# A change to a kernel

A Trainium2 kernel in Tile. Each change is traced through the code before it is run; then its result is given, and at the end why.

## The inputs

From the reference program:

~~~python
D_MODEL = 2048
BATCH = 1
SEQ = 512
DEPTH = 2
HEAD_DIM = 128
N_HEADS_A = D_MODEL // HEAD_DIM
N_KV_A = 4
ROT_DIM = HEAD_DIM // 4
IDX_HEADS = 16
IDX_DIM = 64
IDX_ROT = IDX_DIM // 4
TOPK_MAX = 256
N_HEADS_B = D_MODEL // HEAD_DIM
N_KV_B = 4
BLOCK_Q = 128
PLE_DIM = 256
ROPE_THETA = 500000.0
LN_EPS = 1e-5
N_A_LAYERS = DEPTH // 2
N_B_LAYERS = DEPTH - N_A_LAYERS
ALPHA = (2.0 * DEPTH) ** 0.25
BETA = (8.0 * DEPTH) ** -0.25
WIDTH_A = N_HEADS_A * HEAD_DIM
KVW_A = N_KV_A * HEAD_DIM
SPLITS_A = tuple(int(c) for c in np.cumsum([WIDTH_A, KVW_A, KVW_A, WIDTH_A, IDX_HEADS * IDX_DIM, IDX_DIM]))
COLS_A = WIDTH_A + 2 * KVW_A + WIDTH_A + IDX_HEADS * IDX_DIM + IDX_DIM + IDX_HEADS
WIDTH_B = N_HEADS_B * HEAD_DIM
KVW_B = N_KV_B * HEAD_DIM
kernel_name = "yoco_dsa_stickbreaking_deepnorm_ple"
_drawn_inputs = setup_inputs
def setup_inputs(seed: int = 0) -> dict:
    key = jax.random.key(seed)
    ks = jax.random.split(key, 12)
    nrm = jax.random.normal
    x = nrm(ks[0], (BATCH, SEQ, D_MODEL), jnp.float32)
    p = nrm(ks[1], (DEPTH, BATCH, SEQ, PLE_DIM), jnp.float32)
    positions = jnp.broadcast_to(jnp.arange(SEQ, dtype=jnp.int32)[None, :], (BATCH, SEQ))
    w_in_a = nrm(ks[2], (N_A_LAYERS, D_MODEL, COLS_A), jnp.float32) * D_MODEL ** -0.5
    w_o_a = nrm(ks[3], (N_A_LAYERS, WIDTH_A, D_MODEL), jnp.float32) * (WIDTH_A ** -0.5 * BETA)
    w_kv_b = nrm(ks[4], (D_MODEL, 2 * KVW_B), jnp.float32) * D_MODEL ** -0.5
    w_in_b = nrm(ks[5], (N_B_LAYERS, D_MODEL, 2 * WIDTH_B), jnp.float32) * D_MODEL ** -0.5
    w_o_b = nrm(ks[6], (N_B_LAYERS, WIDTH_B, D_MODEL), jnp.float32) * (WIDTH_B ** -0.5 * BETA)
    ln_g = 1.0 + 0.02 * nrm(ks[7], (DEPTH, D_MODEL), jnp.float32)
    ln_b = 0.02 * nrm(ks[8], (DEPTH, D_MODEL), jnp.float32)
    w_ple = nrm(ks[9], (DEPTH, PLE_DIM, D_MODEL), jnp.float32) * PLE_DIM ** -0.5
    w_ple_gate = nrm(ks[10], (DEPTH, D_MODEL, D_MODEL), jnp.float32) * D_MODEL ** -0.5
    return {"x": x, "p": p, "positions": positions, "w_in_a": w_in_a, "w_o_a": w_o_a,
            "w_kv_b": w_kv_b, "w_in_b": w_in_b, "w_o_b": w_o_b, "ln_g": ln_g, "ln_b": ln_b,
            "w_ple": w_ple, "w_ple_gate": w_ple_gate}
def setup_inputs(seed=0):
    import zlib
    import numpy as np
    out = dict(_drawn_inputs(seed))
    spreads = {}
    factors = {}
    for name, (base, spread) in spreads.items():
        noise = np.random.default_rng([zlib.crc32(name.encode()), seed]).standard_normal(out[name].shape)
        drawn = base * np.exp(spread * noise) if base else spread * noise
        out[name] = __import__('jax').numpy.asarray(drawn.astype(out[name].dtype))
    for name, factor in factors.items():
        out[name] = (out[name] * factor).astype(out[name].dtype)
    return out
~~~

## The kernel

This version passes the check below. Parts that the changes do not touch are left out, as marked.

~~~python
import math
from collections import deque
from contextlib import ExitStack
import concourse.bass as bass
import concourse.tile as tile
from concourse import mybir
from concourse._compat import with_exitstack
from concourse.masks import make_identity
F32 = mybir.dt.float32
F32R = mybir.dt.float32r
I32 = mybir.dt.int32
AF = mybir.ActivationFunctionType
ALU = mybir.AluOpType
PSUM = bass.MemoryType.PSUM
DRAM = bass.MemoryType.DRAM
T = 512
H = T // 2
D = 2048
NK = D // 128
NSEL = 128
# ... lines 21 to 25 left out
C_Q, C_K, C_V, C_G, C_IQ, C_IK = 0, 2048, 2560, 3072, 5120, 6144
# ... lines 27 to 33 left out
for _ in range(3):
# ... lines 35 to 37 left out
def run(gen):
    for _ in gen:
        pass
def steps(gen, n):
    for _ in range(n):
        next(gen, None)
# ... lines 44 to 46 left out
    for i, _ in enumerate(main, 1):
# ... lines 48 to 75 left out
):
# ... lines 77 to 101 left out
    top = ctx.enter_context(tc.tile_pool(name="top", bufs=1))
    ctx.enter_context(tc.tile_pool(name="edge", bufs=1, side="right")).tile([128, 24], F32, name="edge")
    dram = ctx.enter_context(tc.tile_pool(name="dram", bufs=1, space=DRAM))
    psum = ctx.enter_context(tc.tile_pool(name="psum", bufs=1, space=PSUM))
# ... lines 106 to 108 left out
        return psum.tile([128, 512], F32, name=name, tag=f"bank{(i + shift[0]) % 8}")
    def split(hi, lo, src, eng=dve):
# ... lines 111 to 123 left out
    F = [top.tile([128, 4, T], F32, name=f"f{c}") for c in range(4)]
# ... lines 125 to 128 left out
    for _ in range(8):
# ... lines 130 to 132 left out
    units = []
    def add_job(src, c0, n=512, nk=NK, strassen=False):
# ... lines 135 to 149 left out
    def next_raw():
        while sent[0] < len(units) and len(raws) < (6 if homes and sent[0] in kv_units else 2 if sent[0] == 3 else 4 if 5 < sent[0] < 24 else 3):
# ... lines 152 to 157 left out
                raw = top.tile([128, 2, 512], F32, name="raw", tag="raw", bufs=3)
            unit = units[sent[0]]
            if len(unit) == 1:
                _, k, n = unit[0].shape
# ... lines 162 to 166 left out
            else:
                src, a, b, c0, n = unit
# ... lines 169 to 190 left out
    class Ahead:
        def __init__(self, items, n):
            self.items, self.n, self.waiting, self.rest = items, n, deque(), 0
        def prime(self):
            while len(self.waiting) < self.n:
                it = next(self.items, None)
                if it is None:
                    break
                self.waiting.append(it)
            return self
        def __next__(self):
            self.prime()
            if self.rest:
                self.rest -= 1
                return self.waiting.popleft()
            it = next(self.items, None)
            if it is not None:
                self.waiting.append(it)
            return self.waiting.popleft()
    class Fed:
        def __init__(self, ahead):
            self.items, self.waiting = ahead.items, ahead.waiting
# ... lines 213 to 218 left out
        def __next__(self):
            return self.waiting.popleft()
    def weight_parts():
        return tuple(top.tile([128, 512], F32R, name=n, tag=n, bufs=3) for n in ("wh", "wl"))
# ... lines 223 to 239 left out
    def first_items():
        def stream(k2):
# ... lines 242 to 248 left out
            if k2 in (2, 3):
                half = slice(64 * (k2 - 2), 64 * (k2 - 1))
# ... lines 251 to 259 left out
        for k2 in range(NK // 2):
            for c in range(2):
# ... lines 262 to 264 left out
                for a in range(2):
                    wh, wl = weight_parts()
                    if k2 == c == 0:
                        cuts = ((NSEL, T), (0, H), (H, T)) if a == 0 else ((0, T),) * 2
                        for n, (lo, hi) in enumerate(cuts):
                            parts, src = (plain(8 * a), x) if n == 0 else ((wh, wl), raw)
# ... lines 271 to 295 left out
    def gemm_w(items, get, banks, n=512, order=range(NK)):
# ... lines 297 to 336 left out
    def paced(fn, *args):
        was, pinned[0] = pinned[0], True
        fn(*args)
        pinned[0] = was
# ... lines 341 to 346 left out
    def pumped_at(gen, when):
        for i, _ in enumerate(gen):
            if bg and i in when:
                one()
            yield
    def pumped(gen, every=1):
        for i, _ in enumerate(gen):
# ... lines 354 to 359 left out
    def strassen_items(widths, wp, places=None):
        units = [n for n in widths for _ in range(NK // 2)]
# ... lines 362 to 381 left out
                wh = top.tile([128, 512], F32R, name="wh", tag="wh", bufs=3)
# ... lines 383 to 393 left out
    def added_items(src, columns, places, wp, sent_ahead):
# ... lines 395 to 410 left out
        for u in range(n):
# ... lines 412 to 416 left out
            for j in range(2):
                wh = top.tile([128, 512], F32R, name="wh", tag="wh", bufs=3)
# ... lines 419 to 422 left out
                cut = slice(j * 128, (j + 1) * 128)
# ... lines 424 to 428 left out
    def kv_items(room, first, later, third=None):
# ... lines 430 to 434 left out
        def parts(src):
# ... lines 436 to 445 left out
            split(*pair, src)
# ... lines 447 to 451 left out
        for _ in range(2 if third is None else 0):
# ... lines 453 to 455 left out
        for k in range(8):
            raw = next_raw()
            s3 = temp()
            dve.tensor_tensor(s3, raw[:, 0], raw[:, 1], ALU.subtract)
            yield parts(raw[:, 0])
            yield parts(s3)
        def sums():
# ... lines 463 to 466 left out
            dve.tensor_tensor(s2, s1, r0[:, 0], ALU.subtract)
            dve.tensor_tensor(s4, r1[:, 0], s2, ALU.subtract)
# ... lines 469 to 471 left out
        for k in range(8):
            three = ready
            for n, src in enumerate(three):
                if n == 2 and k < 7:
                    ready = sums()
                yield parts(src)
    def gemm_quarters(items, products):
        for k in range(NK // 2):
            for get, outs in products:
                pinned[0] = True
                w = next(items)
                pinned[0] = False
                h, l = get(k)
                for j, out in enumerate(outs):
                    s = slice(j * 128, (j + 1) * 128)
                    mm3(out, (h[:, s], l[:, s]), w, k == 0, k == NK // 2 - 1)
                    yield
    def product_banks(first):
        return [bank((first + i) % 8, f"m{i}").rearrange("p (j t) -> p j t", j=2) for i in range(7)]
    def gemm_s(items, C3, M):
        rows = M[0].shape[1]
        for k in range(NK // 2):
            b11, t1 = ((XH[k][:, s], XL[k][:, s]) for s in (slice(0, H), slice(H, T)))
            if C3[k][0].shape[1] == 4:
                t1 = tuple(part[:, 3] for part in C3[k])
            b21, b22 = ((XH[k + 8][:, s], XL[k + 8][:, s]) for s in (slice(0, H), slice(H, T)))
            t2, t3, t4 = ((C3[k][0][:, i], C3[k][1][:, i]) for i in range(3))
            for j in range(rows):
                pinned[0] = True
                a11, a22, a12, s1, s2, s3, s4 = next(items)
                pinned[0] = False
                terms = ((a11, b11), (a12, b21), (s2, t2), (s3, t3), (s1, t1), (s4, b22), (a22, t4))
                for i, (a, b) in enumerate(terms):
                    first, final = (j == 0, j == 1) if rows == 2 else (i % 2 == 0, i % 2 == 1 or i == 6)
                    mm3(M[i][:, j], a, b, k == 0 and first, k == NK // 2 - 1 and final)
                    yield
    def quarter(x, i, j0=0, rows=2):
        j = j0 + rows * (i % 2 == 0)
        t = H * (i in (1, 2))
        return x[:, j : j + rows, t : t + H]
    def combine_added(M, dst, u):
        m1, m2, m6, m7, m5, m3, m4 = M
        c11, c22, c12, c21 = (dst(i) for i in range(4))
        pinned[0] = True
        act.activation(u, m1, AF.Copy)
        act.activation(c21, m7, AF.Copy)
        act.activation(c22, m5, AF.Copy)
        dve.tensor_tensor(c11, m2, u, ALU.add)
        dve.tensor_tensor(u, m6, u, ALU.subtract)
# ... lines 521 to 531 stand in the diff
        if u is None:
            u = wp.tile([128, 2, H], F32, name="u", tag="u", bufs=1)
        u = u[:, : m1.shape[1]]
        c11, c22, c12, c21 = (dst(i) for i in range(4))
        pinned[0] = True
        act.activation(u, m1, AF.Copy)
        act.activation(c21, m7, AF.Copy)
        act.activation(c22, m5, AF.Copy)
# ... lines 540 to 552 stand in the diff
        u, v, w = (uv[:, n : n + 2] for n in (0, 2, 4))
        z = u if z is None else z
        c11, c22, c12, c21 = (quarter(x, i) for i in range(4))
        pinned[0] = True
        act.activation(u, m1, AF.Copy)
        dve.scalar_tensor_tensor(c11, c11, ALPHA, m2, ALU.mult, ALU.add)
        act.activation(v, m7, AF.Copy)
        dve.tensor_tensor(w, m6, u, ALU.add)
        dve.tensor_tensor(c11, c11, u, ALU.add)
        act.activation(z, m5, AF.Copy)
        dve.scalar_tensor_tensor(c12, c12, ALPHA, m3, ALU.mult, ALU.add)
        dve.scalar_tensor_tensor(c21, c21, ALPHA, m4, ALU.mult, ALU.subtract)
        pinned[0] = False
        return [
            lambda: dve.tensor_tensor(v, v, w, ALU.add),
            lambda: dve.tensor_tensor(w, w, z, ALU.add),
            lambda: dve.tensor_tensor(c21, c21, v, ALU.add),
            lambda: dve.tensor_tensor(v, v, z, ALU.add),
            lambda: dve.tensor_tensor(c12, c12, w, ALU.add),
            lambda: dve.scalar_tensor_tensor(c22, c22, ALPHA, v, ALU.mult, ALU.add),
        ]
    def combine_last(wp, M, dst):
        m1, m2, m6, m7, m5, m3, m4 = M
        u = wp.tile([128, 2, H], F32, name="u", tag="u", bufs=1)
        c11, c22, c12, c21 = (dst(i) for i in range(4))
        pinned[0] = True
        act.activation(u, m1, AF.Copy)
        for out, a, b, op in (
            (c11, m2, u, ALU.add),
            (u, m6, u, ALU.add),
            (c21, m7, u, ALU.add),
            (c22, m5, c21, ALU.add),
            (c12, m5, u, ALU.add),
            (c12, m3, c12, ALU.add),
            (c21, c21, m4, ALU.subtract),
# ... lines 588 to 594 left out
    def stream_sums(k, tf, t1, C3, src=None):
        x0, x1 = src or (fblock(k), fblock(k + 8))
        b21, b22 = x1[:, 0:H], x1[:, H:T]
        def sums():
            dve.tensor_tensor(t1, x0[:, H:T], x0[:, 0:H], ALU.subtract)
            s0, s1, s2 = tf if isinstance(tf, tuple) else (tf[:, i] for i in range(3))
            dve.tensor_tensor(s1, b22, x0[:, H:T], ALU.subtract)
            dve.tensor_tensor(s0, b22, t1, ALU.subtract)
            dve.tensor_tensor(s2, s0, b21, ALU.subtract)
# ... lines 604 to 612 left out
    for k in range(8):
        units.append((xT, k, k + 8, 0, T))
        units.extend((w_in_a, k, k + 8, c, 512) for c in (C_IQ, C_IQ + 512))
# ... lines 616 to 619 left out
    kv_rows = w_in_a[:, C_K : C_K + 1024].rearrange("(k p) (a n) -> k p a n", p=128, a=2)
    for n, k in enumerate((*range(8, NK), *range(8), *PAIRS)):
        kv_units[len(units)] = n
        units.append((kv_rows[k],))
    def add_restored(src, c0, stream):
        for k in (4, 5, 6, None, 7, None, 0, 1, 2, 3):
            if k is None:
                first = 4 * (units[-1][1] == 14)
                units.append((stream.rearrange("(k p) t -> p k t", p=128)[:, first : first + 4, H:T],))
            else:
                units.append((src, 2 * k, 2 * k + 1, c0, 512))
# ... lines 631 to 640 left out
    def add_parts(src, parts, first=0):
        for i, n in enumerate(parts):
            if i >= first:
                add_job(src, sum(parts[:i]), n)
    SEVENS = (1, 2)
    def add_finish(layer, w_o):
        for c in range(3):
            add_job(w_o, c * 512, strassen=c == 0 or c in SEVENS)
        add_parts(w_o, PARTS, 3)
        for c in range(4):
            add_job(w_ple[layer], c * 512, nk=2)
        units.extend((w_ple_gate[layer], 2 * k, 2 * k + 1, BLOCKS[layer][c][0] * 128, 512) for c, k in PAIRED)
        if layer:
            for i in range(2, len(LAST_PARTS)):
                add_job(w_ple_gate[layer], sum(LAST_PARTS[:i]), LAST_PARTS[i], strassen=i < 5)
        else:
# ... lines 657 to 670 stand in the diff
    held = [dram.tile([128, 4, T], F32, name=f"held{i}") for i in range(2)]
    add_restored(w_in_b, D, x2)
    for g in range(1, 4):
        add_job(w_in_b, D + g * 512)
    add_finish(1, w_o_b)
    copies = []
    def restore(raw, k, by):
        hi, lo = XH[k][:, H:T], XL[k][:, H:T]
        if by is act or copies:
# ... lines 680 to 682 left out
        dve.tensor_tensor(lo, raw[:, k % 4], hi.bitcast(F32), ALU.subtract)
    def restored_items(between, by=dve, put=bg.extend):
        for k, n in ((0, 6), (4, 2)):
            yield from plain_items([(512, n)])
# ... lines 687 to 690 left out
        yield from plain_items([(512, 8)])
# ... lines 692 to 714 left out
    turned_keys = [dram.tile([128, 4, 128], F32, name=f"kd{g}") for g in range(4)]
# ... lines 716 to 719 left out
    def turn_blocks(blocks, src):
        out = blocks.rearrange("p b (t i) -> p b t i", t=4)
        dve.transpose(out, src.rearrange("p t (b j) -> p b t j", b=4))
    def returned(held, blocks, rows):
        nc.sync.dma_start(held, blocks)
        for b in range(4):
            yield
            nc.sync.dma_start(rows(b), held.rearrange("(a j) b n -> b j a n", a=4)[b])
# ... lines 728 to 733 left out
    ss = tc.tile_pool
# ... lines 735 to 746 left out
    held_t1 = dram.tile([128, 4, T], F32, name="heldt1")
    waiting = deque()
    held_g = {g: dram.tile([128, 4, T], F32, name=f"heldg{g}") for g in (1, 2)}
    held_q = [dram.tile([128, 4, T], F32, name=f"heldq{g}") for g in range(3)]
    def all_items():
        yield from first_items()
        yield from plain_items([(80, NK), *[(512, NK)] * 3])
    items = Ahead(all_items(), 2)
# ... lines 755 to 769 left out
    late = slice(NSEL, T)
    def index_piece(c, j, rw):
# ... lines 772 to 774 left out
        def turn():
            sw = ip.tile([128, LATE], F32, name="isw", tag="isw", bufs=2)
            dve.stream_shuffle(sw, rw, HALF_SWAP_8)
            dve.tensor_tensor(sw, sw, Si[:, late], ALU.mult)
            dve.tensor_tensor(rw, rw, Ci[:, late], ALU.mult)
# ... lines 780 to 815 left out
    gemm = first_pair(two)
    gemm = pumped_at(gemm, (*(46 + 5 * i // 2 for i in range(28)), *range(120, 128, 2)))
# ... lines 818 to 837 left out
    def topk(i):
# ... lines 839 to 844 left out
        def more():
# ... lines 846 to 888 left out
    def queries(g, where):
        banks = [bank(b, "q") for b in where]
        yield from gemm_w(items, plain, banks)
# ... lines 892 to 895 left out
        at = 4 * (g < 2)
# ... lines 897 to 899 left out
    def both():
        yield from queries(0, (4, 5, 6, 7))
        yield from queries(1, (3, 4, 5, 6))
    gemm = pumped_at(both(), (*range(0, 32, 2), *range(34, 104, 3), *range(104, 128, 2)))
# ... lines 904 to 911 left out
    for _ in index_scores():
# ... lines 913 to 917 left out
    sp = pc_.enter_context(ss(name="spa", bufs=1, side="right"))
    u, t3, t4 = (sp.tile([128, 2, T], F32, name=n) for n in ("u", "t3", "t4"))
# ... lines 920 to 926 left out
    run(gemm)
    def pair(first, name):
        return [bank((first + j) % 8, name) for j in range(2)]
    def half(row, t):
        return lambda k: (XH[k + row][:, t : t + H], XL[k + row][:, t : t + H])
    def summed(i):
        return lambda k: tuple(part[:, k] for part in CA[i])
    gemm = pumped(queries(2, (7, 0, 1, 2)), 3)
# ... lines 935 to 941 left out
    temps = [F[3][:, n] for n in range(4)] + [t3[:, n] for n in range(2)]
    kv = Ahead(kv_items([None, sp], temps[:2], temps[4:], temps[2:4]), 6)
    paced(kv.prime)
    run(gemm)
    kv.n = 4
    Kf, Vf = F[1], F[2]
    c11, c12, c21, c22 = Kf[:, 0:2], Kf[:, 2:4], Vf[:, 0:2], Vf[:, 2:4]
    rounds = [bg.pop() for _ in range(len(bg) - 2)][::-1]
    for n, k in zip((0, 1, 2, 3, 5, 6, 8, 9), range(8)):
        bg.insert(n, lambda k=k: split(XH[k][:, H:T], XL[k][:, H:T], T1[1][k]))
    m2, m4 = pair(3, "m2"), pair(5, "m4")
    run(pumped(gemm_quarters(kv, ((half(8, 0), m2), (summed(2), m4))), 2))
    paced(rounds[0])
    for j in range(2):
        paced(act.activation, c11[:, j], m2[j], AF.Copy)
    for j in range(2):
        paced(lambda: act.activation(c21[:, j], m4[j], AF.Copy, scale=-1.0))
    bg.append(rounds[1])
    m1, m7 = pair(1, "m1"), pair(7, "m7")
    run(pumped_at(gemm_quarters(kv, ((half(0, 0), m1), (summed(1), m7))), (0,)))
    for j in range(2):
        paced(act.activation, c22[:, j], m7[j], AF.Copy)
    m6, m5, m3 = pair(3, "m6"), pair(5, "m5"), pair(7, "m3")
    gemm = gemm_quarters(kv, ((summed(0), m6), (half(0, H), m5), (half(8, H), m3)))
    for j in range(2):
        steps(gemm, 8)
        paced(act.activation, u[:, j], m1[j], AF.Copy)
        paced(dve.tensor_tensor, c11[:, j], c11[:, j], m1[j], ALU.add)
    steps(gemm, 42 - 16)
    def rest_items():
        yield from restored_items(lambda: None, act, lambda some: waiting.extendleft(reversed(some)))
        yield from plain_items([(512, NK)])
    two = [flat[0][:, 4 * n : 4 * n + 4].rearrange("p a t -> p (a t)") for n in range(2)]
    pinned[0] = True
    third, fourth = (t.rearrange("p a t -> p (a t)") for t in (t3, t4))
    places = [two[n % 2] for n in range(7)] + [(third, fourth, two[1], two[0])[n % 4] for n in range(14)] + [two[1], third, fourth]
    added = added_items(w_in_a, (C_G + 512, C_G + 1024, C_Q + 1536), places, sp, range(7, 21))
    items = Ahead(added, 2).prime()
    pinned[0] = False
    steps(gemm, 2)
    for j in range(2):
        paced(dve.tensor_tensor, u[:, j], u[:, j], m6[j], ALU.add)
    steps(gemm, 2)
    for j in range(2):
        paced(act.activation, c12[:, j], m5[j], AF.Copy)
# ... lines 987 to 993 stand in the diff
    def key_rows(g, rows=slice(0, 128)):
        return Kf[rows, :, g * 128 : (g + 1) * 128]
    def key_turns(g):
        blocks = sp.tile([128, 4, 128], F32, name="kx", tag="kx", bufs=2)
        paced(turn_blocks, blocks, key_rows(g))
        yield
        yield from returned(
            turned_keys[g], blocks, lambda b: key_rows(g, slice(32 * b, 32 * b + 32)) if b else KP[32 * g : 32 * g + 32]
        )
# ... lines 1003 to 1009 left out
    for n, g in enumerate((1, 2, 3)):
        M = product_banks(1 - n)
        gemm = pumped_at(gemm_s(items, C3A, M), PUMPS[n])
        if n == 1:
            bg.extend(rounds[2:])
            steps(gemm, 6)
            for k in range(4):
                turns = key_turns(k)
                for ahead in (5, 13, 2, 2, 2, 1):
                    next(turns, None)
                    steps(gemm, ahead)
        if n == 2:
            bg.extend(turned_rows(KP, lambda g: key_rows(g, slice(0, 32)), by_place, by_token))
        if n == 2:
            steps(gemm, 84)
            nc.gpsimd.dma_start(F[0][:, 0:2], held_q[0][:, 0:2])
        run(gemm)
        drain()
        if n < 2:
            bg.extend(combine_added(M, lambda i: quarter(F[3], i), u[:, :, 0:H]))
            bg.extend(lambda j=j: act.activation(F[3][:, j], F[3][:, j], AF.Silu) for j in range(4))
            bg.append(lambda g=g: nc.gpsimd.dma_start(held_g[g], F[3]))
    nc.gpsimd.dma_start(F[0][:, 2:4], held_q[0][:, 2:4])
    items = Ahead(rest_items(), 2).prime()
    spare_u = pq.tile([128, T], F32, name="wk", tag="wk", bufs=1).rearrange("p (j t) -> p j t", j=2)
    late = deque(combine_added(M, lambda i: quarter(F[3], i), spare_u))
    pc_.close()
    pkv_ = ExitStack()
    pkv = pkv_.enter_context(ss(name="pkv", bufs=1, side="right"))
    K = [tuple(pkv.tile([128, T], F32R, name=f"k{s}{g}") for s in "hl") for g in range(4)]
    V = [tuple(pkv.tile([128, 512], F32R, name=f"v{s}{t}") for s in "hl") for t in range(4)]
    shift[0] = 6
    def split_query(g, h):
        q = tuple(pkv.tile([128, T], F32R, name=f"q{s}", tag=f"q{s}", bufs=4) for s in "hl")
        split(*q, F[g][:, h])
        return q
    def split_value(t):
        split(*V[t], Vf[:, t])
    def split_key(g):
        split(*(by_token(k) for k in K[g]), key_rows(g).rearrange("p a (t i) -> p a t i", t=4))
    rows = packed_rows()
    turns = turned_rows(rows, lambda h: F[3][0:32, h])
# ... lines 1052 to 1060 left out
    def scores(g, i):
        w = 128 * (i + 1)
        s = slice(i * 128, w)
        sm = pb.tile([128, 4, 4], F32, name="sm", tag="sm", bufs=2)
        P[i] = pb.tile([128, 4, 384 + 128 * (i % 2)], F32, name="p", tag=f"p{i % 2}")
        for h in range(4):
# ... lines 1067 to 1079 left out
            if (g, i, h) == (0, 3, 3):
                waiting.extend((*late, pack_rows, *[lambda: None] * 3, *turns))
# ... lines 1082 to 1086 left out
    class Apply:
        def __init__(self, g, i):
            self.g, self.i, self.made, self.used, self.ready = g, i, 0, 0, deque()
# ... lines 1090 to 1098 left out
        def values(self):
            d = slice(self.g * 128, (self.g + 1) * 128)
            kb = self.used
            mm3(self.po, [v[:, d] for v in V[kb]], self.ready.popleft(), kb == 0, kb == self.i)
# ... lines 1103 to 1108 left out
    gate_tiles = deque((rows, swapped[-1], Cq, Sq))
# ... lines 1110 to 1113 left out
    def one_waiting():
        with tc.issue_after(newest["exp"].ins), tc.issue_after(newest["soft"].ins):
            waiting.popleft()()
# ... lines 1117 to 1128 left out
    def filling():
        for g in (0, 3):
            banks = mm_banks("g")
            yield from gemm_w(items, plain, banks, order=range(NK) if g else (*range(8, NK), *range(8)))
            gated(g, banks)
    fill = filling()
    def beside(order, following, values):
        for c in order.replace(" ", ""):
# ... lines 1137 to 1140 left out
            elif c == "S":
                next(following)
# ... lines 1143 to 1155 left out
        (1, 1): "S T f S T S f V S f V ff",
        (1, 2): "S T f S T f V S f T V S f V ffff",
        (1, 3): "fffff S T f S T f V S T f V S T f V ff V f",
        (3, 2): "S T f S T f V S T f V S f V fffff",
        (3, 3): "T ff T f V T f V T f V f V",
    }
    for g in (2, 3):
        OTHERS[g, 0] = "S T S f S f V S fff"
        OTHERS[g, 1] = "S T f S T S f V S f V ff"
    def first_query(h):
        Q[0, h] = split_query(0, h)
    for ahead, fn, n in (
        (1, lambda _: late.popleft()(), 0), (1, lambda _: late.popleft()(), 0), (1, split_key, 0),
        (2, first_query, 0), (2, first_query, 1), (2, split_value, 0), (1, split_value, 1), (1, first_query, 2),
        (1, split_key, 1), (1, first_query, 3),
    ):
        steps(fill, ahead)
        paced(fn, n)
    waiting.extend((
        *[lambda: None] * 2, lambda: split_key(2), lambda: split_key(3),
        lambda: nc.gpsimd.dma_start(F[1], held_q[1]), *[lambda: None] * 2, lambda: split_value(2), lambda: None,
        lambda: split_value(3), lambda: nc.gpsimd.dma_start(F[2], held_q[2]),
    ))
    first = scores(0, 0)
    beside("S f S f S f S fff", first, None)
    run(first)
    for g in range(4):
        for i in range(4):
# ... lines 1184 to 1186 left out
            run(following)
# ... lines 1188 to 1193 left out
    run(fill)
# ... lines 1195 to 1201 left out
    def finish_layer(layer, resid, last, keep, early, ahead):
        def chunk_rows(src, c):
            return src[c * 512 : (c + 1) * 512, :].rearrange("(j p) t -> p j t", p=128)
# ... lines 1205 to 1211 left out
        def parts_of(src):
            parts = tuple(lp.tile([128, T], F32R, name=n, tag=n, bufs=2) for n in ("th", "tl"))
            split(*parts, src)
# ... lines 1215 to 1232 left out
        def centre_block(n, by):
            dve.tensor_tensor(fblock(n), fblock(n), by, ALU.subtract)
        def centred_residual(n):
            y = fblock(n)
            dve.scalar_tensor_tensor(y, y, ALPHA, cen, ALU.mult, ALU.subtract)
        def onto(n, b):
            dve.tensor_tensor(fblock(n), fblock(n), b, ALU.add)
# ... lines 1240 to 1244 left out
        def outer_sums(k):
            x0, x1 = fblock(k), fblock(k + 8)
            dve.tensor_tensor(uv[:, 3], x0[:, H:T], x0[:, 0:H], ALU.subtract)
            dve.tensor_tensor(uv[:, 1], x1[:, H:T], x0[:, H:T], ALU.subtract)
        def inner_sums(k):
            x1 = fblock(k + 8)
            dve.tensor_tensor(uv[:, 0], x1[:, H:T], uv[:, 3], ALU.subtract)
            dve.tensor_tensor(uv[:, 2], uv[:, 0], x1[:, 0:H], ALU.subtract)
# ... lines 1253 to 1260 left out
        gemm = gemm_w(wo, plain, banks, order=PAIRS)
# ... lines 1262 to 1264 left out
        def lows(k):
            for n in (k, k + 8):
                dve.tensor_tensor(XL[n], fblock(n), XH[n].bitcast(F32), ALU.subtract)
        def high_sums(k):
            act.activation(four[k][0], uv[:, 0:4], AF.Copy)
        def low_sums(k):
            dve.tensor_tensor(four[k][1], uv[:, 0:4], four[k][0].bitcast(F32), ALU.subtract)
# ... lines 1272 to 1296 left out
        for c in SEVENS:
            M = product_banks(3 - c)
# ... lines 1299 to 1313 left out
            late = combine_onto(uv, M, F[c], F[2][:, 2].rearrange("p (j t) -> p j t", j=2) if c == 1 else None)
# ... lines 1315 to 1323 left out
        E8 = [
            kept.enter_context(tc.tile_pool(name=f"e{i}{layer}", bufs=1, side="right")).tile([128, 4, T], F32, name=f"E{i}")
# ... lines 1326 to 1360 left out
        gemm = pumped_at(gemm_w(wo, plain, banks, 256), often)
# ... lines 1362 to 1429 left out
        def last_gate(gitems, gemm, two):
# ... lines 1431 to 1473 left out
            M = product_banks(6)
# ... lines 1475 to 1477 left out
            late = combine(None, M, left.__getitem__, some().rearrange("p (j t) -> p j t", j=2))
# ... lines 1479 to 1481 left out
            M = [four[i // 2][:, i % 2 : i % 2 + 1] for i in range(7)]
# ... lines 1483 to 1526 left out
        gemm = gemm_two(gitems, plain, two)
# ... lines 1528 to 1541 left out
        with tc.tile_pool(name=f"pe{layer}", bufs=1, side="right") as ep:
# ... lines 1543 to 1579 left out
    shared = []
    def first_sums(E8):
        shared.extend(E8)
        for k in (4, 3):
            C3.extend(c3_tiles(pc_.enter_context(tc.tile_pool(name=f"pc{k}", bufs=1)), k))
# ... lines 1585 to 1593 left out
    def first_blocks(gemm):
# ... lines 1595 to 1606 left out
        run(gemm)
# ... lines 1608 to 1611 left out
    def gate_items():
        yield from restored_items(lambda: bg.append(lambda: split_keys(1)))
        yield from plain_items([(512, NK)] * 3)
    C3.extend(c3_tiles(pc_.enter_context(tc.tile_pool(name="pc1", bufs=1)), 1))
    V, K = ([tuple(spots[n : n + 2]) for n in where] for where in ((0, 2, 4, 6), (8, 14) * 2))
    Q, A = ([tuple(spots[n : n + 2]) for n in where] for where in ((18, 12, 16, 10), (20, 22)))
    def split_keys(g):
        src = Kf[:, :, g * 128 : (g + 1) * 128].rearrange("p a (t i) -> p a t i", t=4)
        split(*(by_token(k) for k in K[g]), src)
    def split_values(t):
        split(*V[t], Vf[:, t])
    def split_scaled(g, i):
        if g < 2:
            qh, ql = Q[i]
            src = F[g][:, i]
        else:
            qh, ql = (q.rearrange("p (h q) -> p h q", h=4) for q in Q[i])
            src = F[g][:, :, i * 128 : (i + 1) * 128]
        act.activation(qh, src, AF.Copy, scale=HSCALE)
        dve.scalar_tensor_tensor(ql, src, HSCALE, qh.bitcast(F32), ALU.mult, ALU.subtract)
    with tc.tile_pool(name="sp", bufs=1) as sp:
        Kf, Vf = shared
        def pair(first, name):
            return [bank((first + j) % 8, name) for j in range(2)]
        def half(row, t):
            return lambda k: (XH[k + row][:, t : t + H], XL[k + row][:, t : t + H])
        def summed(i):
            return lambda k: (C3[k][0][:, i], C3[k][1][:, i])
        c11, c12, c21, c22 = Kf[:, 0:2], Kf[:, 2:4], Vf[:, 0:2], Vf[:, 2:4]
        u, t3 = F[3][:, 2:4], F[1][:, 0:2]
        def beside(gemm, pieces):
# ... lines 1643 to 1647 left out
            run(gemm)
        sp.tile([128, 2, H], F32, name="u", tag="u", bufs=1)
        kv_room.append(sp)
        items = kitems
        items.n, items.rest = 6, 2
        paced(items.prime)
        items.n = 4
# ... lines 1655 to 1661 left out
        m2, m4 = pair(5, "m2"), pair(7, "m4")
        beside(
            gemm_quarters(items, ((half(8, 0), m2), (summed(2), m4))),
# ... lines 1665 to 1675 left out
        for j in range(2):
            paced(act.activation, c11[:, j], m2[j], AF.Copy)
        for j in range(2):
            paced(lambda: act.activation(c21[:, j], m4[j], AF.Copy, scale=-1.0))
        m1, m7 = pair(1, "m1"), pair(3, "m7")
        beside(
            gemm_quarters(items, ((half(0, 0), m1), (summed(1), m7))),
            {0: (lower(7, H),)},
        )
        for j in range(2):
            paced(act.activation, u[:, j], m1[j], AF.Copy)
            paced(dve.tensor_tensor, c11[:, j], c11[:, j], m1[j], ALU.add)
        for j in range(2):
            paced(act.activation, c22[:, j], m7[j], AF.Copy)
        m6, m5, m3 = pair(5, "m6"), pair(7, "m5"), pair(1, "m3")
        gemm = gemm_quarters(items, ((summed(0), m6), (half(0, H), m5), (half(8, H), m3)))
        def third_pass(gemm, following, u, t3, c12, m6, m5, m3):
            steps(gemm, 42)
            pinned[0] = True
            following.prime()
            pinned[0] = False
            steps(gemm, 2)
            for j in range(2):
                paced(dve.tensor_tensor, u[:, j], u[:, j], m6[j], ALU.add)
            steps(gemm, 2)
            for j in range(2):
                paced(act.activation, c12[:, j], m5[j], AF.Copy)
            run(gemm)
# ... lines 1704 to 1727 stand in the diff
        for j in range(2):
            paced(act.activation, c22[:, j], m7[j], AF.Copy)
        m6, m5, m3 = pair(3, "m6"), pair(5, "m5"), pair(7, "m3")
        gemm = gemm_quarters(items, ((summed(0), m6), (half(0, H), m5), (half(8, H), m3)))
# ... lines 1732 to 1759 stand in the diff
                items = Ahead(gate_items(), 2).prime()
                combined = combine_last(sp, M, lambda i: quarter(dst, i))
            else:
                bg.extend(combine(sp, M, lambda i: quarter(dst, i)))
                bg.extend(lambda t=t: split_values(t) for t in range(4))
                bg.append(lambda: split_keys(0))
                bg.extend(lambda i=i: split_scaled(0, i) for i in (3, 1, 2))
    pv_.close()
    px = pc_.enter_context(ss(name="px", bufs=1))
    def gate_first(banks):
        for kb in (*range(8, NK), *range(8)):
            wh, wl = next(items)
            for j, out in enumerate(banks):
                s = slice(j * 128, (j + 1) * 128)
# ... lines 1774 to 1786 left out
    class Sticks:
        units = [(3, 3), (1, 1), (3, 2), (1, 0), (3, 1), (2, 2), (3, 0), (2, 1), (0, 0), (2, 0)]
# ... lines 1789 to 1793 left out
        def diagonal(self, u):
            return u < 10 and self.units[u][0] == self.units[u][1]
        def totals(self, kb):
            return slice(96, 128) if kb % 2 else slice(0, 1)
        def logits(self, u):
            i, kb = self.units[u]
            z = self.state[u] = bank(4 + u % 2 if u else 7, "z")
            ks = slice(kb * 128, (kb + 1) * 128)
# ... lines 1802 to 1816 left out
        def plus(self, u):
            z, e = self.state[u]
            sp = work()
            dve.scalar_tensor_tensor(sp, z, 0.0, e, ALU.max, ALU.add)
            self.state[u] = z, sp
        def high(self, u):
            i, kb = self.units[u]
            z, sp = self.state[u]
            if kb < i:
                total = self.total.pop(i)
                if kb % 2:
                    dve.tensor_tensor(sp[0:1], sp[0:1], total[0:1], ALU.add)
                else:
                    rows = slice(96, 128)
                    dve.scalar_tensor_tensor(sp[rows], total[rows], ident[rows, 127:128], sp[rows], ALU.mult, ALU.add)
            hi = px.tile([128, 512], F32R, name="sh", tag="sh", bufs=2)
            dve.tensor_copy(hi, sp)
# ... lines 1834 to 1837 left out
            self.state[u] = z, sp, hi
        def low(self, u):
            z, sp, hi = self.state[u]
            lo = px.tile([128, 512], F32R, name="sl", tag="sl", bufs=2)
            dve.tensor_tensor(lo, sp, hi.bitcast(F32), ALU.subtract)
            self.state[u] = z, hi, lo
        def weights(self, u):
            i, kb = self.units[u]
# ... lines 1846 to 1850 left out
            if kb:
                rows = self.totals(kb)
                total = self.total[i] = self.total.pop((i, kb))
                dve.tensor_tensor(total[rows], total[rows], z[rows], ALU.subtract)
# ... lines 1855 to 1859 left out
        def values(self, u):
            i, kb = self.units[u]
# ... lines 1862 to 1869 left out
        def leave(self, u):
            i, kb = self.units[u]
# ... lines 1872 to 1879 left out
        def turn(self, s, gaps):
            late = self.diagonal(s)
# ... lines 1882 to 1930 left out
        for _ in range(min(n, len(bg))):
# ... lines 1932 to 1944 left out
    items = Fed(items)
    gemm = gate_first(banks)
# ... lines 1947 to 1949 left out
        for _ in range(n):
# ... lines 1951 to 2036 left out
~~~

## The check

Each version is built for the chip and then run in the instruction-level simulator with its race detector on. The run must end, and the outputs must be finite and agree with the reference within bounds. A version can fail by a data race, a semaphore race, a deadlock, NaN or inf, wrong values, a read of memory that it has not written, or a refusal by the build. The simulator fills memory that was never written with NaN and refuses most reads of bytes that still belong to an earlier tile. Tile gives a tile its slot at its first write; tiles of one tag take their slots in the order in which the code first writes them, while other ready work may be reordered; a deadlock over slots is found when the kernel is built. The race detector takes semaphore waits and drains, with what follows from them, as order. Queue order serves between TensorE's matmuls and transposes, except in the row-tile case below; on another engine it does not order a compute instruction's write after an earlier compute instruction's read, whatever the distance. It also counts as data races, when nothing orders them, two engines on one PSUM bank and 32-partition quadrant, reads included; two matmuls from different row tiles of one tiling mode into one bank and quadrant; and two Pool instructions in which different Q7 cores both read or both write the same 16 partitions, the cores being counted from each operand's start partition. A wait on an engine's compute instruction covers its earlier compute instructions. Most reads of SBUF or PSUM bytes last written under another tensor's name are refused, padding included.

## Change 1, to the kernel above

~~~diff
--- before.py
+++ after.py
@@ -521,11 +521,10 @@
         pinned[0] = False
         paced(dve.tensor_tensor, c12, m3, c22, ALU.subtract)
         return [
-            lambda: dve.tensor_tensor(c22, c22, c21, ALU.subtract),
-            lambda: dve.tensor_tensor(c21, c21, m4, ALU.add),
+            lambda: dve.tensor_tensor(c21, u, c21, ALU.subtract),
+            lambda: dve.tensor_tensor(c22, c22, c21, ALU.add),
+            lambda: dve.tensor_tensor(c21, c21, m4, ALU.subtract),
             lambda: dve.tensor_tensor(c12, c12, u, ALU.subtract),
-            lambda: dve.tensor_tensor(c21, u, c21, ALU.subtract),
-            lambda: dve.tensor_tensor(c22, c22, u, ALU.add),
         ]
     def combine(wp, M, dst, u=None):
         m1, m2, m6, m7, m5, m3, m4 = M
@@ -540,13 +539,12 @@
         dve.tensor_tensor(c11, m2, u, ALU.add)
         dve.tensor_tensor(u, m6, u, ALU.add)
         pinned[0] = False
-        def onto(c):
-            dve.tensor_tensor(c, c, u, ALU.add)
         paced(dve.tensor_tensor, c12, m3, c22, ALU.add)
         return [
+            lambda: dve.tensor_tensor(c21, c21, u, ALU.add),
             lambda: dve.tensor_tensor(c22, c22, c21, ALU.add),
             lambda: dve.tensor_tensor(c21, c21, m4, ALU.subtract),
-            *(lambda c=c: onto(c) for c in (c12, c21, c22)),
+            lambda: dve.tensor_tensor(c12, c12, u, ALU.add),
         ]
     def combine_onto(uv, M, x, z=None):
         m1, m2, m6, m7, m5, m3, m4 = M
@@ -657,14 +655,14 @@
             for i in (2, 3, 4):
                 add_job(w_ple_gate[layer], (BLOCKS[layer][i][0] * 128,), PARTS[i], strassen=i == 4)
     add_finish(0, w_o_a)
-    kv_rows = w_kv_b.rearrange("(k p) (a n) -> k p a n", p=128, a=2)
+    query_rows = w_in_b[:, :1024].rearrange("(k p) (a n) -> k p a n", p=128, a=2)
     for n, k in enumerate((*range(8, NK), *range(8), *PAIRS)):
         kv_units[len(units)] = n
-        units.append((kv_rows[k],))
-    query_rows = w_in_b[:, :1024].rearrange("(k p) (a n) -> k p a n", p=128, a=2)
+        units.append((query_rows[k],))
+    kv_rows = w_kv_b.rearrange("(k p) (a n) -> k p a n", p=128, a=2)
     for n, k in enumerate((*range(8, NK), *range(8), *PAIRS), 32):
         kv_units[len(units)] = n
-        units.append((query_rows[k],))
+        units.append((kv_rows[k],))
     for g in (2, 3):
         add_job(w_in_b, g * 512, strassen=True)
     x2 = dram.tile([D, T], F32, name="x2")
@@ -987,7 +985,7 @@
     run(gemm)
     for j in range(2):
         paced(act.activation, t3[:, j], m3[j], AF.Copy)
-    for out, more in ((c21, c22), (c22, c12), (c12, t3), (c12, u), (c21, u), (c22, u)):
+    for out, more in ((c22, u), (c21, c22), (c22, c12), (c12, t3), (c12, u)):
         bg.append(lambda out=out, more=more: dve.tensor_tensor(out, out, more, ALU.add))
     homes.clear()
     KP = packed_rows()
@@ -1704,24 +1702,40 @@
             for j in range(2):
                 paced(act.activation, t3[:, j], m3[j], AF.Copy)
         def last_sums(u, t3, c12, c21, c22):
-            for out, more in ((c21, c22), (c22, c12), (c12, t3), (c12, u), (c21, u), (c22, u)):
+            for out, more in ((c22, u), (c21, c22), (c22, c12), (c12, t3), (c12, u)):
                 bg.append(lambda out=out, more=more: dve.tensor_tensor(out, out, more, ALU.add))
-        query_items = Ahead(kv_items([None, sp], [F[0][:, n] for n in (2, 3)], []), 4)
+        kv = Ahead(kv_items([None, sp], [F[0][:, n] for n in (2, 3)], []), 4)
         homes[2] = F[3][:, 0:2]
-        third_pass(gemm, query_items, u, t3, c12, m6, m5, m3)
+        third_pass(gemm, kv, u, t3, c12, m6, m5, m3)
         last_sums(u, t3, c12, c21, c22)
-        items = query_items
+        items = kv
+        turned_queries = [dram.tile([4, 128, 4, 128], F32, name=f"qd{g}") for g in range(2)]
+        def query_turn(g, t):
+            blocks = sp.tile([128, 4, 128], F32, name="qx", tag="qx", bufs=2)
+            paced(turn_blocks, blocks, shared[g][:, t].rearrange("p (a n) -> p a n", a=4))
+            nc.sync.dma_start(turned_queries[g][t], blocks)
+        def query_back(g, b):
+            src = turned_queries[g].rearrange("t (a j) b n -> b j t a n", a=4)[b]
+            nc.sync.dma_start(F[g][32 * b : 32 * b + 32].rearrange("p t (a n) -> p t a n", a=4), src)
         c11, c12, c21, c22 = F[0][:, 0:2], F[0][:, 2:4], F[1][:, 0:2], F[1][:, 2:4]
         t3 = F[2][:, 0:2]
         m2, m4 = pair(3, "m2"), pair(5, "m4")
-        run(pumped_at(gemm_quarters(items, ((half(8, 0), m2), (summed(2), m4))), range(4, 32, 4)))
+        gemm = pumped_at(gemm_quarters(items, ((half(8, 0), m2), (summed(2), m4))), range(3, 27, 5))
+        for t in range(2):
+            steps(gemm, 10)
+            query_turn(0, t)
+        run(gemm)
         drain()
         for j in range(2):
             paced(act.activation, c11[:, j], m2[j], AF.Copy)
         for j in range(2):
             paced(lambda: act.activation(c21[:, j], m4[j], AF.Copy, scale=-1.0))
         m1, m7 = pair(7, "m1"), pair(1, "m7")
-        run(gemm_quarters(items, ((half(0, 0), m1), (summed(1), m7))))
+        gemm = gemm_quarters(items, ((half(0, 0), m1), (summed(1), m7)))
+        for g, t in ((0, 2), (0, 3), (1, 0), (1, 1), (1, 2), (1, 3)):
+            steps(gemm, 5)
+            query_turn(g, t)
+        run(gemm)
         for j in range(2):
             paced(act.activation, u[:, j], m1[j], AF.Copy)
             paced(dve.tensor_tensor, c11[:, j], c11[:, j], m1[j], ALU.add)
@@ -1732,28 +1746,32 @@
         items = strassen_stream([512] * 2, sp)
         third_pass(gemm, items, u, t3, c12, m6, m5, m3)
         last_sums(u, t3, c12, c21, c22)
-        turned_queries = [dram.tile([128, 4, 128], F32, name=f"qd{h}") for h in range(8)]
-        def turns_of(held, n, place):
-            blocks = F[3][:, n % 2].rearrange("p (b n) -> p b n", b=4)
-            paced(turn_blocks, blocks, place(slice(0, 128)))
+        def key_turns(g):
+            s = slice(g * 128, (g + 1) * 128)
+            blocks = F[3][:, g % 2].rearrange("p (b n) -> p b n", b=4)
+            paced(turn_blocks, blocks, F[0][:, :, s])
             yield
-            yield from returned(held, blocks, lambda b: place(slice(32 * b, 32 * b + 32)))
-        def key_place(g):
-            return lambda rows: Kf[rows, :, g * 128 : (g + 1) * 128]
-        def query_place(g, t):
-            return lambda rows: F[g][rows, t].rearrange("p (a n) -> p a n", a=4)
-        queries_of = [[(turned_queries[4 * g + t], t, query_place(g, t)) for t in range(4)] for g in range(2)]
-        keys_of = [(turned_keys[g], g, key_place(g)) for g in range(4)]
+            yield from returned(turned_keys[g], blocks, lambda b: Kf[32 * b : 32 * b + 32, :, s])
+        Vf = F[1]
         for n in (2, 3):
             dst = F[n]
             M = product_banks(3 - n)
             gemm = pumped_at(gemm_s(items, C3, M), (13, 20, 27, 34, 41, 53, 65, 77, 89, 101, 104, 107, 110))
-            steps(gemm, 4)
-            for unit in (*keys_of, *queries_of[0]) if n == 2 else queries_of[1]:
-                turns = turns_of(*unit)
-                for ahead in (4, 4, 1, 1, 1, 2):
-                    next(turns, None)
-                    steps(gemm, ahead)
+            if n == 2:
+                steps(gemm, 44)
+                for g in range(4):
+                    turns = key_turns(g)
+                    for ahead in (4, 9, 0, 0, 0, 2):
+                        next(turns, None)
+                        steps(gemm, ahead)
+                for b in range(4):
+                    query_back(0, b)
+                    steps(gemm, 1)
+            else:
+                steps(gemm, 104)
+                for b in range(4):
+                    query_back(1, b)
+                    steps(gemm, 1)
             run(gemm)
             drain()
             if n == 3:
~~~

### Trace

1. The hunks, in order.
 - `combine_added`: five deferred lambdas become four. `c21 = u - c21` now comes first, and the `m4` read moves from second to third. It touches PSUM tiles and SBUF quarters.
 - `combine`: five deferred become four, with `u` added to `c21` first. The `m4` read moves from second to third.
 - Unit list: layer 1 query rows now precede the kv rows, with the same shapes and `kv_units` numbers.
 - Layer 0 key sums: six adds become five.
 - `last_sums`: the same six to five. `kv` replaces `query_items`. New DRAM tiles `qd{g}` [4,128,4,128] and a new tag `qx` in `sp` (2 bufs of 2 KiB per partition). `query_turn` calls are placed between gemm steps.
 - The last two chunks: keys are turned from `F[0]`, `Vf = F[1]`, and `query_back` fills `F[0]` and `F[1]`.

2. Algebra of `combine_added`. On entry `u = m6 - m1`, `c21 = m7`, `c22 = m5`, `c12 = m3 - m5`. Old results: `c22 = m5 - m7 + u`, `c21 = u - m7 - m4`, `c12 = m3 - m5 - u`. New: `c21 = u - m7`; `c22 = m5 + u - m7`; `c21 = u - m7 - m4`; `c12` as before. The values are equal.

3. Algebra of `combine`. `u = m6 + m1`. Old: `c22 = m5 + m7 + u`, `c21 = m7 - m4 + u`, `c12 = m3 + m5 + u`. New: `c21 = m7 + u`, `c22 = m5 + m7 + u`, `c21 - m4`, `c12 + u`. Equal.

4. Five adds for six. With `c22 = m7`, `c21 = -m4`, `c12 = m5`: `c22 = m7 + u`; `c21 = -m4 + m7 + u`; `c22 = m7 + u + m5`; `c12 = m5 + m3 + u`. These equal the old sums.

5. Who runs the four lambdas of `combine_added`? For n = 0 and 1 they go onto `bg`, and the next trip's `PUMPS` or `drain()` runs them. Banks: `product_banks(1 - n)` starts at 1, 0, -1. In the order `m1, m2, m6, m7, m5, m3, m4` the seventh bank is 7 for n = 0, while n = 1 takes 0 to 6. It is 6 for n = 1, while n = 2 takes 7, 0 to 5. So a later `m4` read blocks no bank of the next trip. That part closes.

6. For n = 2 the list is not put on `bg`: `late = deque(combine_added(M, lambda i: quarter(F[3], i), spare_u))`. The startup loop has exactly two entries `lambda _: late.popleft()()`. The rest leaves by `if (g, i, h) == (0, 3, 3): waiting.extend((*late, pack_rows, ...))`. Before the change the two popped were `c22 - c21` and `c21 + m4`, so the last PSUM operand was read before attention and only SBUF sums stayed. Now the two popped are `c21 = u - c21` and `c22 += c21`; left are `c21 - m4` and `c12 - u`. `m4` therefore stays live until after group 0's fourth score block has been issued.

7. Which bank is that, and is it wanted earlier? `product_banks(-1)` gives index 5 for `m4`; with the starting shift at zero (its line is left out) the tag is `bank5`. Then `shift[0] = 6`, so `bank(7)` maps to (7 + 6) % 8 = 5. The shift puts the free bank 6 at index 0, the M banks at indices 1 to 6, and `m4` at index 7. The `psum` pool has `bufs=1`, so the next tile of `bank5` cannot get its slot until `c21 - m4` is done.

8. Who writes index 7 between startup and (0, 3, 3)? In that stretch run the fill gemm with `mm_banks("g")` (four banks in use by `gemm_w` at n = 512), score tiles of four heads in blocks i = 0 to 3, the value accumulator `self.po`, and whatever turns the probabilities for `self.ready`. The index lines of `scores`, `Apply` and `mm_banks` are left out. Four fill banks plus score, turn and value banks leave little room for one idle bank through ten score-value blocks; the old list's release of `m4` within the two pops fits a bank soon needed.

9. Could the scheduler hoist the late read over the block? The entries of `waiting` run through `one_waiting`, inside `tc.issue_after(newest["exp"].ins)` and `newest["soft"].ins`. Each traced instruction on those engines gets an edge to an already issued exponent or softmax instruction. The `m4` subtraction is thus behind softmax work of block (0, 3). If `bank5` feeds scores or values before that, the chain is: new tile waits for `m4` release, `m4` release waits for the late DVE read, the read waits for a softmax step, and that step waits for the new tile or for PE work queued behind it. That is a cycle found when slots are assigned.

10. Layer 1 query turns. Is `shared[0][:, 0]` complete at step 10 of the first gemm? It is `c11`, written by paced copies and the add of `m1`; `last_sums` never touches it. Slices 2 and 3 and all of `shared[1]` are turned only after `drain()`. Closed.

11. Layout of `query_back`. Blocks hold (token group a, j), b, (head, i). The source `"t (a j) b n -> b j t a n"` reaches `F[g][32b + j, t, (a n)]`, the old placement for each t. The t step of 65536 elements is four a steps of 16384, so the dims merge. The DMA starts each destination at partition 32b through dim 0, as the Trainium skill's DMA page requires. Closed.

12. Overwrites. `query_back(0, b)` writes `F[0]` after all four `key_turns` have read it. `query_back(1, b)` overwrites `Vf = F[1]` at step 104. Pumps before that index are 13, 20, 27, 34, 41, 53, 65, 77, 89, 101: ten. `bg` holds four combine lambdas and four `split_values`, so the values are read at the eighth pump. Tile orders the DMA behind those reads. Closed.

13. Space: `qx` adds 4 KiB per partition inside `sp`. The full total cannot be formed from the printed lines, so it stays a lesser doubt. In `last_gate` the consumer of `combine`'s shortened list is also left out.

14. Weighing. The arithmetic and the layer 1 moves hold. The first fault met is the `m4` bank held over the start of layer 0 attention: two pops no longer reach its last read, and the remaining read is tied behind softmax. The forecast is a slot deadlock at build, with the exact bank use of the unprinted score lines as the remaining doubt.

Verdict before the run: it deadlocks (chance of passing: 22 in 100).

### Result

The version deadlocked.

~~~text
DeadlockException: Deadlock detected!
Tile o_4841 (needed by I-4891, InstMatmult from kernel.py::114) is waiting for a slot of tag 'bank5' of pool 'psum' (bufs=1); all of that tag's slots are held by m6_4135.
Tile raw_4915 (needed by I-4916, InstDMACopy from kernel.py::185) is waiting for a slot of tag 'raw' (without tag= or offset=, a tile's tag is its name) of pool 'top' (bufs=3); all of that tag's slots are held by raw_4818, raw_4820, raw_4913.
Tile wh_4917 (needed by I-4919, InstActivation from kernel.py::93) is waiting for a slot of tag 'wh' (without tag= or offset=, a tile's tag is its name) of pool 'top' (bufs=3); all of that tag's slots are held by wh_4762, wh_4822, wh_4882.
If the tiles on a line above must be live at the same time, raise bufs= for their tag or give some of them another tag.
  line 2051, in kernel: with tile.TileContext(nc, schedule_with_timeline_sim=True) as tc:
~~~

## Trying a fix

Steps 6 to 9 found it: `m6_4135` is the seventh product bank, the operand `m4`, on `bank5`, and `o_4841` is the tile the matmul I-4891 waits to write there. The `raw` and `wh` lines likely follow. The read, now third, needs a third startup pop; two empty entries then keep the queue's old positions.

~~~diff
--- before.py
+++ after.py
@@ -1077,5 +1077,5 @@
                 waiting.extend(lambda h=h: following_query(g, h) for h in range(g == 1, 4))
             if (g, i, h) == (0, 3, 3):
-                waiting.extend((*late, pack_rows, *[lambda: None] * 3, *turns))
+                waiting.extend((*late, *[lambda: None] * 2, pack_rows, *[lambda: None] * 3, *turns))
             if (g, i, h) == (3, 3, 3):
                 waiting.extend(lambda n=n: split(*plain(n), fblock(n)) for n in (0, 8, 1, 9))
@@ -1164,5 +1164,6 @@
         Q[0, h] = split_query(0, h)
     for ahead, fn, n in (
-        (1, lambda _: late.popleft()(), 0), (1, lambda _: late.popleft()(), 0), (1, split_key, 0),
+        (1, lambda _: late.popleft()(), 0), (1, lambda _: late.popleft()(), 0), (0, lambda _: late.popleft()(), 0),
+        (1, split_key, 0),
         (2, first_query, 0), (2, first_query, 1), (2, split_value, 0), (1, split_value, 1), (1, first_query, 2),
         (1, split_key, 1), (1, first_query, 3),
~~~

The third pop issues `c21 - m4` before any score block, so `bank5` is free before attention, as in the passing kernel. Its `ahead` of 0 leaves the fill steps alone, and one SBUF sum plus two empty entries equal the three old ones. Every pop finds an entry: the list has four. Open are `combine` in `last_gate`, where the `m4` read also moved to third place, and the space and order of the `qx` turns; a second hidden fault is the main risk. Chance of passing: 77 in 100.

The patched version passed the check.

The run confirms that the third pop frees `bank5` in time and that no second fault was hidden; it was not run on a chip. The patch cures the fault, and the four-operation list stays. It gives up deferring the `m4` subtraction past startup. The two empty entries were not run apart, so their need is unproven. The doubts over `last_gate` and the `qx` turns did not materialise; no other printed place needs mending.

## Why change 1 failed

The rule comes from the build's message: with `bufs=1`, a bank's next tile gets no slot until the last use of its holder. Before the change, the second lambda was `c21 + m4`, so the two startup pops issued the list's one PSUM read before any score block. Only SBUF sums were left for `waiting`.

On a chip. The build stops while the instructions are being ordered, so no program exists and nothing reaches a chip.

The trace in hindsight. The forecast was right, by the right cause. Steps 6 and 7 decided it: two pops no longer reach `m4`, and index 5 gives `bank5`. Step 8's "ten score-value blocks" rests on left-out loop lines and is unsupported. Step 7's zero starting shift was an assumption, which the message bears out. Step 9's ring through softmax is a guess that fits, since the message names the waiting tiles but not the edges. The patched version keeps step 13's `qx` tiles and `combine`'s shortened list, so those doubts are settled for the check.

To carry over. When a list of deferred operations is reordered or shortened and a consumer pops a fixed count early, find which entry is the last use of a tile whose slot is wanted again, here the last PSUM read, and whether that count still reaches it before the slot's next tile is first written.
